# A change to a kernel

A Trainium2 kernel in raw Bass for eight cores. Each change is traced through the code before it is run; then its result is given, and at the end why.

## The inputs

From the reference program:

~~~python
D_MODEL = 2048
BATCH = 2
SEQ = 8192
DEPTH = 1
DEC_BATCH = 128
DEC_SEQ = 4
PAST_LEN = 16384
PAGE_SIZE = 128
HEAD_DIM = 64
N_HEADS = D_MODEL // (2 * HEAD_DIM)
N_KV_HEADS = 4
GROUP = N_HEADS // N_KV_HEADS
ATT_W = N_HEADS * HEAD_DIM
KV_W = N_KV_HEADS * HEAD_DIM
WINDOW = 128
BLOCK = WINDOW
D_CONV = D_MODEL // 2
CONV_W = 31
N_BRANCH = 2
D_FF = 4 * D_MODEL
IN_W = ATT_W + 2 * KV_W + 2 * D_CONV + N_BRANCH * D_MODEL
EPS = 1e-6
NEG = -1e30
ATTN_SCALE = HEAD_DIM ** -0.5
kernel_name = "hybrid_swa_sink_conformer_gated_decode_step"
def setup_inputs(seed: int = 0) -> dict:
    key = jax.random.key(seed)
    ks = jax.random.split(key, 24)
    f32 = jnp.float32
    def nrm(k, shape, scale):
        return jax.random.normal(k, shape, f32) * scale
    return {
        "x_prompt": nrm(ks[0], (BATCH, SEQ, D_MODEL), 1.0),
        "x_sample": nrm(ks[1], (DEC_BATCH, DEC_SEQ, D_MODEL), 1.0),
        "cache_k": nrm(ks[2], (DEPTH, DEC_BATCH, WINDOW, N_KV_HEADS, HEAD_DIM), 1.0),
        "cache_v": nrm(ks[3], (DEPTH, DEC_BATCH, WINDOW, N_KV_HEADS, HEAD_DIM), 1.0),
        "state_conv": nrm(ks[4], (DEPTH, DEC_BATCH, CONV_W - 1, D_CONV), 0.5),
        "norm1_g": 1.0 + nrm(ks[5], (DEPTH, D_MODEL), 0.02),
        "w_in": nrm(ks[6], (DEPTH, D_MODEL, IN_W), D_MODEL ** -0.5),
        "b_gate": nrm(ks[7], (DEPTH, N_BRANCH * D_MODEL), 0.01),
        "sink": nrm(ks[8], (DEPTH, N_HEADS), 0.5),
        "w_attn_o": nrm(ks[9], (DEPTH, ATT_W, D_MODEL), ATT_W ** -0.5),
        "conv_w": nrm(ks[10], (DEPTH, CONV_W, D_CONV), CONV_W ** -0.5),
        "conv_b": nrm(ks[11], (DEPTH, D_CONV), 0.01),
        "cln_g": 1.0 + nrm(ks[12], (DEPTH, D_CONV), 0.02),
        "cln_b": nrm(ks[13], (DEPTH, D_CONV), 0.01),
        "w_conv_o": nrm(ks[14], (DEPTH, D_CONV, D_MODEL), D_CONV ** -0.5),
        "w_out": nrm(ks[15], (DEPTH, D_MODEL, D_MODEL), D_MODEL ** -0.5),
        "norm2_g": 1.0 + nrm(ks[16], (DEPTH, D_MODEL), 0.02),
        "w_up": nrm(ks[17], (DEPTH, D_MODEL, D_FF), D_MODEL ** -0.5),
        "w_down": nrm(ks[18], (DEPTH, D_FF, D_MODEL), D_FF ** -0.5),
        "norm_f_g": 1.0 + nrm(ks[19], (D_MODEL,), 0.02),
    }
~~~

## The kernel

This version passes the check below. Parts that the changes do not touch are left out, as marked.

~~~python
import numpy as np
from contextlib import ExitStack
from dataclasses import dataclass
import concourse.bass as bass
import concourse.mybir as mybir
from concourse.bass_utils import run_bass_kernel_spmd
F32 = mybir.dt.float32
BF16 = mybir.dt.bfloat16
AF = mybir.ActivationFunctionType
ALU = mybir.AluOpType
AX = mybir.AxisListType
D = 2048
DFF = 8192
EPS = 1e-6
NEG = 1e30
SCALE = 0.125
NCORES = 8
NTOK = 2112
GROUPS = [dict(nb=5, b0=0, halo=128, samp=0), dict(nb=6, b0=5, halo=0, samp=0), dict(nb=5, b0=11, halo=0, samp=64)]
TMAX = 768
V_G1, V_G2, V_GF, V_BG, V_CB, V_LG, V_LB, V_SK, V_SS, V_N = 0, 16, 32, 48, 80, 88, 96, 104, 120, 121
class Done:
    def __init__(self, sem, step=1):
        self.sem, self.step, self.n, self.at = sem, step, 0, {}
    def out(self, *key):
        self.n += self.step
        self.at[key] = self.n
        return self.sem, self.step
    def of(self, *key):
        return self, self.at.get(key, 0)
    def all(self):
        return self, self.n
class Counting:
    def wait_ge(self, sem, v):
        return self
    def then_inc(self, sem, v):
        return self
    def matmul(self, **k):
        return self
    def transpose(self, **k):
        return self
    def activation(self, **k):
        return self
    def copy(self, **k):
        return self
    def memset(self, **k):
        return self
    def tensor_copy(self, **k):
        return self
    def tensor_tensor(self, **k):
        return self
    def tensor_scalar(self, **k):
        return self
    def scalar_tensor_tensor(self, **k):
        return self
    def tensor_reduce(self, **k):
        return self
    def copy_predicated(self, **k):
        return self
    def reciprocal(self, **k):
        return self
    def dma_start(self, **k):
        return self
class Engine:
    def __init__(self, e):
        self.e, self.seen = e, {}
    def wait_ge(self, done, v):
        if self.seen.get(id(done), 0) < v:
            self.seen[id(done)] = v
            self.e.wait_ge(done.sem, v)
# ... lines 71 to 89 left out
def build():
    nc = bass.Bass("TRN2", target_bir_lowering=False)
    es = ExitStack()
    with es:
        def din(name, shape, dt=F32):
            return nc.dram_tensor(name, list(shape), dt, kind="ExternalInput").ap()
        def dout(name, shape, dt=F32):
            return nc.dram_tensor(name, list(shape), dt, kind="ExternalOutput").ap()
# ... lines 98 to 107 left out
        vecs = din("vecs", [128, V_N])
# ... lines 109 to 117 left out
        uscr = nc.dram_tensor("uscr", [3, 8, 128, 800], BF16, kind="Internal").ap()
        sscr = nc.dram_tensor("sscr", [8, 128, 560], BF16, kind="Internal").ap()
        def sb(name, shape, dt):
            return es.enter_context(nc.sbuf_tensor(name, list(shape), dt))
        N_ = sb("N", [128, 16 * TMAX], BF16)
        R2 = sb("R2", [128, 16 * TMAX], F32)
        MIX = sb("MIX", [128, 12800], BF16)
        GT = sb("GT", [128, 6400], F32)
        wsl = [sb(f"w{i}", [128, 16, 512], BF16) for i in range(3)]
        TMP = sb("TMP", [128, 2304], F32)
        AT = sb("AT", [128, 4128], BF16)
        PTn = [sb(f"PTn{i}", [128, 128], BF16) for i in range(2)]
        ring = [sb(f"ring{i}", [128, 384], F32) for i in range(2)]
        wd = [sb(f"wd{i}", [128, 32, 32], BF16) for i in range(2)]
        vec = sb("vec", [128, V_N], F32)
# ... lines 133 to 139 left out
        RS = sb("RS", [128, TMAX], F32)
# ... lines 141 to 145 left out
        ps = [es.enter_context(nc.psum_tensor(f"ps{i}", [128, 512], F32)) for i in range(8)]
        psb = [p[:, :].bitcast(BF16) for p in ps]
        def done(name, step=1):
            return Done(es.enter_context(nc.semaphore(name)), step)
        MM, AC, VE, PO = done("pe_sums"), done("act_tiles"), done("dve_tiles"), done("pool_tiles")
# ... lines 151 to 158 left out
        L_X = [done(f"land_X{i}", 16) for i in range(4)]
# ... lines 160 to 163 left out
        r2f = R2[:, :]
# ... lines 165 to 171 left out
        PT = AT[:, 2080:2080 + 2048]
# ... lines 173 to 185 left out
        def mk(g):
            G = Grp()
# ... lines 188 to 209 left out
            def view(nk, c):
                nonlocal o
                v = r2b[:, o:o + nk * c].rearrange("p (k c) -> p k c", c=c)
                o += nk * c
                return v
# ... lines 215 to 245 left out
                G.Kc, G.vca, G.vcb = KcT, vca, vcb
                G.kS = G.kT[:, :, 128 + G.TP:128 + G.TP + 64].rearrange("p k (t q b) -> p k t q b", t=4, q=8)
            G.L = G.TP + 28
            size = (4 * G.L + (2048 if G.SA else 0)) * 2
            G.nX = min(4, 25600 // size)
            G.X, G.XS = [], []
            for i in range(G.nX):
                a = i * size // 2
                G.X.append(mxb[:, a:a + 4 * G.L].rearrange("p (g c) -> p g c", c=G.L))
                G.XS.append(mxb[:, a + 4 * G.L:a + 4 * G.L + 2048].rearrange("p (g r b) -> p g r b", g=4, b=16) if G.SA else None)
            G.nwd = 5 if G.SA else 8
            G.wd = wd + [gtf[:, 3328 + 512 * j + (1536 if G.SA else 0):3840 + 512 * j + (1536 if G.SA else 0)].bitcast(BF16)
                         .rearrange("p (a b) -> p a b", b=32) for j in range(G.nwd - 2)]
# ... lines 259 to 263 left out
        Gs = [mk(g) for g in range(len(GROUPS))]
        def stores_over(G, span):
            if G.g == 0:
                return []
            two = 4 * Gs[G.g - 1].NM
            return [L_y[j] for j in range(8) if span[0] < two * (j + 1) and two * j < span[1]]
        slabs = []
        for G in Gs:
# ... lines 272 to 281 left out
        def put(kind, G=None, **k):
            it = It(kind, G, **k)
            plan.append(it)
            return it
        def take(r, by, *key):
            at[r] = (at.get(r, -1) + 1) % len(rings[r])
            b = rings[r][at[r]]
            old = held.get(b)
            held[b] = (by, key)
            return b, old
        def slab():
            here[0] += 1
            put("slab", i=here[0])
        def dense(kind, G, by, *key, **k):
            b, free = take("d", by, *key)
            it = put(kind, G, i=here[0], b=b, free=free, **k)
            slab_last[here[0]] = (kind, G.g, it.a, it.m, it.c)
            return it
        nst = [0]
        acc = {}
        def stat(it, which):
            key = (it.G.g, which, it.c)
            it.free2 = acc.get(key)
            if it.free2 is None:
                acc[key] = (AC, ("sq0",) + key)
            else:
                it.n = nst[0]
                nst[0] += 1
                acc[key] = (PO, ("acc", it.n))
            G = it.G
            G.summed[which, it.c] = acc[key]
        nring = [0]
        def run(main, side=None, per=1.0):
            credit = 0.0
            for _ in main:
                credit += per
                while side is not None and credit >= 1.0:
                    credit -= 1.0
                    if next(side, "end") == "end":
                        side = None
            return side
        def drain(g):
            if g is not None:
                for _ in g:
                    pass
        def norm_first(G):
            put("xs_load", G)
            for x in range(2):
                b, free = take("d", AC, "rs", G.g, x)
                put("xs_sq", G, c=x, b=b, free=free)
                put("rstd1", G, c=x, b=b)
                for k in range(16):
                    put("xs_row", G, c=x, m=k)
# ... lines 335 to 348 left out
        def norm_apply(G):
            put("xa", G, m=0, a=1)
            put("xa", G, m=1, a=1)
            yield
            for k in range(16):
                put("xa_row", G, m=k)
                if k + 2 < 16:
                    put("xa", G, m=k + 2, a=1)
                yield
        def ua_stage(G, hf):
            slab()
            for m in range(4):
                for c in range(2):
                    dense("ua", G, AC, "ua", G.g, hf, m, c, a=hf, m=m, c=c)
                    yield
        def ub_stage(G, hf):
            slab()
            if hf == 0:
                put("ub0", G)
            for m in range(4):
                for c in range(2):
                    dense("ub", G, AC, "tu", G.g, hf, m, c, a=hf, m=m, c=c, n=nring[0])
                    nring[0] += 1
                    yield
            put("us", G, a=hf)
        def kv_stage(G):
# ... lines 375 to 386 left out
            put("kv1", G)
        def q_stage(G, hf):
            slab()
            for m in range(4):
                for c in range(2):
                    dense("q", G, VE, "q", G.g, hf, m, c, a=hf, m=m, c=c)
                    yield
        def conv_stage(G):
            for ch in range(G.nwd):
                put("wd", G, m=ch)
            yield
            for ch in range(G.nX):
                put("X", G, m=ch)
            yield
            for ch in range(8):
                got = [take("C", AC, "c", G.g, ch, j) for j in range(len(G.segs))]
                put("conv", G, m=ch, bs=tuple(b for b, _ in got), frees=tuple(f for _, f in got))
                if ch + G.nX < 8:
                    put("X", G, m=ch + G.nX)
                if ch + G.nwd < 8:
                    put("wd", G, m=ch + G.nwd)
                put("conv_out", G, m=ch, bs=tuple(b for b, _ in got))
                if ch:
                    put("csum", G, m=ch - 1)
                yield
            put("csum", G, m=7)
            yield
            two = []
            for c in range(2):
                b, free = take("C", AC, "lnM", G.g, c)
                b2, free2 = take("C", VE, "lnV", G.g, c)
                two.append(put("ln_sum", G, c=c, b=b, free=free, b2=b2, free2=free2))
            yield
            for c in range(2):
                put("ln_stat", G, c=c, b=two[c].b, b2=two[c].b2)
            yield
            tiles = [(ch, c) for c in range(2) for ch in range(8)]
            for k in range(16 + 4):
                if k < 16:
                    put("ln_e", G, m=tiles[k][0], c=tiles[k][1], n=k)
                if 0 <= k - 2 < 16:
                    put("ln_r", G, m=tiles[k - 2][0], c=tiles[k - 2][1], n=k - 2)
                if 0 <= k - 4 < 16:
                    put("ln", G, m=tiles[k - 4][0], c=tiles[k - 4][1])
                if k % 2:
                    yield
        def att_stage(G):
            if G.SA:
                put("kc", G)
                put("vs8", G)
            units = []
            for a in range(2):
                if a == 1 and G.SA:
                    units += [("s", p) for p in range(8)]
                units += [("p", i, a) for i in range(G.nb)]
            n = len(units)
            G.nu = n
            G.units = units
            for k in range(n + 3):
                x = units[k] if k < n else None
                if 0 <= k - 2 < n:
                    put("att_n" if units[k - 2][0] == "p" else "smp_n", G, m=k - 2, u=units[k - 2])
                if x and x[0] == "p":
                    b, free = take("S", AC, "cs", G.g, k, 0)
                    b2, free2 = take("S", AC, "cs", G.g, k, 1)
                    fresh = k < 2 or units[k - 1][0] == "s" or units[k - 2][0] == "s" or units[k - 2][2] != x[2]
                    put("att_s1", G, m=k, u=x, b=b, free=free, b2=b2, free2=free2, flag=fresh)
                elif x:
                    b, free = take("S", VE, "sa", G.g, k, 0)
                    b2, free2 = take("S", VE, "sa", G.g, k, 1)
                    put("smp_s", G, m=k, u=x, b=b, free=free, b2=b2, free2=free2)
                if x is None or x[0] == "p":
                    yield
                if x and x[0] == "p":
                    b, free = take("S", VE, "cp", G.g, k, 0)
                    b2, free2 = take("S", VE, "cp", G.g, k, 1)
                    put("att_s0", G, m=k, u=x, b=b, free=free, b2=b2, free2=free2)
                if 0 <= k - 3 < n:
                    y = units[k - 3]
                    if y[0] == "p":
                        flag = k % 2 == 1
                        b, free = take("O", AC if flag else VE, "ya", G.g, y[2], y[1])
                        put("att_v", G, m=k - 3, u=y, b=b, free=free, flag=flag)
                    else:
                        b, free = take("O", VE, "ya", G.g, 0, "s", y[1])
                        put("smp_v", G, m=k - 3, u=y, b=b, free=free)
                if 0 <= k - 2 < n:
                    y = units[k - 2]
                    if y[0] == "p":
                        b, free = take("T", VE, "pt", G.g, k - 2)
                        put("att_t", G, m=k - 2, u=y, b=b, free=free)
                    else:
                        b, free = take("T", AC, "pt", G.g, k - 2)
                        put("smp_t", G, m=k - 2, u=y, b=b, free=free)
                if 0 <= k - 1 < n:
                    put("att_e" if units[k - 1][0] == "p" else "smp_e", G, m=k - 1, u=units[k - 1])
                if k + 1 < n and units[k + 1] == ("s", 0):
                    put("qc", G)
                yield
        def gate_stage(G, cb, which):
            slab()
            for m in range(4):
                for c in range(2):
                    dense("gate", G, AC, "gate", G.g, which, cb, m, c, a=cb * 2 + which, m=m, c=c)
                    yield
        def mix_stage(G, cb, side=None):
            slab()
            if cb == 0:
                for m in range(4):
                    for c in range(2):
                        dense("ao", G, VE, "ao", G.g, cb, m, c, a=cb, m=m, c=c)
                        yield
                drain(side)
                for c in range(2):
                    for m in range(4):
                        dense("co", G, VE, "co", G.g, cb, m, c, a=cb, m=m, c=c)
                        yield
            else:
                for m in range(4):
                    for c in range(2):
                        dense("ao", G, VE, "ao", G.g, cb, m, c, a=cb, m=m, c=c)
                        dense("co", G, VE, "co", G.g, cb, m, c, a=cb, m=m, c=c)
                        yield
        def fin_stat(G, c, which):
            b, free = take("d", AC, "root", G.g, which, c)
            put("root", G, a=which, c=c, b=b, free=free)
        def out_stage(G):
            for m in (0, 1, 2, 3, 12, 13, 14, 15):
                put("xr", G, m=m)
            for cb in (1, 2, 0, 3):
                slab()
                for mm_ in range(4):
                    m = cb * 4 + mm_
                    for c in range(2):
                        stat(dense("out", G, VE, "h", G.g, m, c, m=m, c=c), 0)
                        yield
# ... lines 523 to 560 left out
        def store(G, m, k, c):
            put("y", G, m=m, a=k, c=c, i=ny[0])
            ny[0] += 1
        def fin_rows(G, c, m0, m1):
            for m in range(m0, m1):
                put("fin1", G, m=m, c=c)
                if m % 4 == 3 and (m < 12 or c == 0):
                    store(G, m - 3, 4, c)
                elif m > 11 and m % 2 == 1 and c == 1:
                    store(G, m - 1, 2, c)
        def fin_stage(G):
            for c in range(2):
                fin_stat(G, c, 1)
            yield
            for m in range(16):
                put("fin", G, m=m)
                if m % 2 == 1:
                    store(G, m - 1, 2, -1)
                yield
# ... lines 580 to 582 left out
        for G in Gs:
# ... lines 584 to 588 left out
            run(q_stage(G, 0))
            rings["d"] = list(range(4))
            conv = conv_stage(G)
            next(conv)
            att = att_stage(G)
            na = 4 * G.nb + 6 + (8 if G.SA else 0)
            for st_ in (q_stage(G, 1), ub_stage(G, 0), ua_stage(G, 1), ub_stage(G, 1)):
                att = run(st_, att, na / 32 + 0.001)
                if st_.__name__ == "ua_stage":
                    next(conv)
            drain(att)
            conv = run(gate_stage(G, 0, 0), conv, 1)
            conv = run(gate_stage(G, 0, 1), conv, 1)
            rings["d"] = list(range(8))
            run(mix_stage(G, 0, conv), conv, 1)
            for cb in range(1, 4):
                run(gate_stage(G, cb, 0))
                put("xr", G, m=3 * cb + 1)
# ... lines 607 to 629 left out
        def tensor(e):
            pe = Engine(e)
            def freed(free):
                if free:
                    pe.wait_ge(*free[0].of(*free[1]))
            def landed(it):
                pe.wait_ge(*L_w[it.i % 3].of("slab", it.i))
            def normed(G, kc, lo, n):
                for x, (l0, w) in enumerate(G.th):
                    if l0 < lo + n and lo < l0 + w:
                        pe.wait_ge(*VE.of("nT", G.g, kc, x))
            def from_n(it, out, lo, n, m):
                G, w = it.G, wsl[it.i % 3]
                freed(it.free)
                landed(it)
                for kc in range(16):
                    normed(G, kc, lo, n)
                    ins = e.matmul(out=out, lhsT=w[:, kc, m * 128:(m + 1) * 128], rhs=G.nT[:, kc, lo:lo + n],
                                   start=(kc == 0), stop=(kc == 15))
                ins.then_inc(*MM.out(it.kind, G.g, it.a, it.m, it.c))
            for it in plan:
# ... lines 651 to 681 left out
                    for kc in range(16):
                        normed(G, kc, t0, w)
                        ins = e.matmul(out=ps[it.b][0:w, 0:256], lhsT=G.nT[:, kc, t0:t0 + w],
                                       rhs=wsl[it.i % 3][:, kc, 256:512], start=(kc == 0), stop=(kc == 15))
                    ins.then_inc(*MM.out("v", G.g, 0, it.m, 0))
                elif kind == "conv":
                    i, wi = it.m % G.nX, it.m % G.nwd
                    pe.wait_ge(*L_X[i].of(G.g, it.m))
                    pe.wait_ge(*L_wd[wi].of(G.g, it.m))
                    for j, (c0, n, smp) in enumerate(G.segs):
                        freed(it.frees[j])
                        for s in range(8):
                            for g in range(4):
                                rhs = G.XS[i][:, g, 4 * s:4 * s + 4, :] if smp else G.X[i][:, g, c0 + 4 * s:c0 + 4 * s + n]
                                ins = e.matmul(out=ps[it.bs[j]][32 * g:32 * g + 32, 0:n], lhsT=G.wd[wi][:, g * 8 + s, :],
                                               rhs=rhs, start=(s == 0), stop=(s == 7))
                        ins.then_inc(*MM.out("conv", G.g, it.m, j))
                elif kind == "ln_sum":
                    c0, n = G.ch[it.c]
                    freed(it.free)
                    pe.wait_ge(*VE.of("s1", G.g, 7))
                    e.matmul(out=ps[it.b][:, 0:n], lhsT=onesC[:, :], rhs=G.S1[:, c0:c0 + n], start=True,
                             stop=True).then_inc(*MM.out("lnM", G.g, it.c))
# ... lines 705 to 835 left out
        def scalar(e):
            act = Engine(e)
            act.wait_ge(*L_vec.of("vec"))
            for it in plan:
# ... lines 840 to 888 left out
                elif kind == "k":
# ... lines 890 to 895 left out
                    e.activation(out=G.kT[:, it.m, lo + c0:lo + c0 + n], in_=ps[it.b][:, 0:n],
                                 func=AF.Copy).then_inc(*AC.out("k", G.g, it.m, it.c))
                elif kind == "kv1" and not G.last:
                    act.wait_ge(*AC.of("k", G.g, 1, 1))
                    e.copy(out=ckT[:, :, :], in_=G.kT[:, :, G.TP:G.TP + 128]).then_inc(*AC.out("ckT", G.g))
                    act.wait_ge(*VE.of("v", G.g, G.nb))
                    e.copy(out=cvt[:, :], in_=G.vt[:, G.nb, :]).then_inc(*AC.out("cvt", G.g))
                elif kind == "conv_out":
                    lo, hi = (8 + 2 * it.m) * G.NM, (10 + 2 * it.m) * G.NM
                    for x in range(2):
                        if lo < G.o_u[0] + (x + 1) * 4 * G.UW and G.o_u[0] + x * 4 * G.UW < hi:
                            act.wait_ge(*L_us[x].of(G.g))
                        if G.SA and hi > G.o_ub[0]:
                            act.wait_ge(*L_ss[x].of(G.g))
                    if G.SA:
                        act.wait_ge(*L_vs8.of(G.g))
                    for j, (c0, n, smp) in enumerate(G.segs):
                        act.wait_ge(*MM.of("conv", G.g, it.m, j))
                        e.activation(out=G.c[:, it.m, c0:c0 + n], in_=ps[it.bs[j]][:, 0:n], func=AF.Identity,
                                     bias=vec[:, V_CB + it.m:V_CB + it.m + 1]).then_inc(*AC.out("c", G.g, it.m, j))
                elif kind == "csum":
                    act.wait_ge(*AC.of("c", G.g, it.m, len(G.segs) - 1))
                    if it.m > 1:
                        act.wait_ge(*PO.of("s2", G.g, it.m - 1))
                    e.activation(out=G.S2 if it.m == 0 else G.cq, in_=G.c[:, it.m, :],
                                 func=AF.Square).then_inc(*AC.out("cq", G.g, it.m))
                elif kind == "ln_stat":
                    c0, n = G.ch[it.c]
                    act.wait_ge(*MM.of("lnM", G.g, 0))
                    act.wait_ge(*MM.of("lnM", G.g, it.c))
                    e.activation(out=G.S1[:, c0:c0 + n], in_=ps[it.b][:, 0:n],
                                 func=AF.Copy).then_inc(*AC.out("lnM", G.g, it.c))
                    act.wait_ge(*VE.of("lnV", G.g, it.c))
                    e.activation(out=G.S2[:, c0:c0 + n], in_=G.S2[:, c0:c0 + n], func=AF.Sqrt,
                                 bias=EPS).then_inc(*AC.out("lnR", G.g, it.c))
                elif kind == "ln":
                    c0, n = G.ch[it.c]
                    ch = it.m
                    for by in stores_over(G, G.o_s):
                        act.wait_ge(*by.of("y", G.g - 1))
                    act.wait_ge(*VE.of("r", G.g, ch, it.c))
                    e.activation(out=G.sT[:, ch, c0:c0 + n], in_=G.c[:, ch, c0:c0 + n], func=AF.Silu,
# ... lines 938 to 974 left out
                elif kind == "att_v" and it.flag:
                    _, i, a = it.u
                    act.wait_ge(*MM.of("pv", G.g, it.m))
                    e.activation(out=G.qT[:, a * 4:a * 4 + 4, i * 128:i * 128 + 128],
                                 in_=ps[it.b][:, :].rearrange("p (g q) -> p g q", g=4),
                                 func=AF.Copy).then_inc(*AC.out("ya", G.g, a, i))
                elif kind == "gate":
                    which, cb = it.a % 2, it.a // 2
# ... lines 983 to 985 left out
                    act.wait_ge(*MM.of("gate", G.g, it.a, it.m, it.c))
                    if cb:
                        act.wait_ge(*VE.of("mix", G.g, cb - 1, it.m, it.c))
                    elif which == 0:
                        act.wait_ge(*VE.of("u", G.g, 1, 3, 1))
                    else:
                        act.wait_ge(*MM.of("conv", G.g, 7, len(G.segs) - 1))
                    if which and cb == 0 and G.SA:
                        act.wait_ge(*L_o[2].of("u"))
                        act.wait_ge(*L_o[3].of("kv"))
                    e.activation(out=(G.gB if which else G.tA)[:, it.m, c0:c0 + n], in_=ps[it.b][:, 0:n], func=AF.Tanh,
                                 scale=0.5, bias=hbg[:, jj:jj + 1]).then_inc(*AC.out("gate", G.g, which, cb, it.m, it.c))
                elif kind in ("out", "dn"):
# ... lines 999 to 1002 left out
                    if kind == "out":
                        act.wait_ge(*VE.of("h", G.g, it.m, it.c))
                        e.activation(out=G.n2[:, it.m, c0:c0 + n], in_=hv, func=AF.Copy,
                                     scale=vec[:, V_G2 + it.m:V_G2 + it.m + 1]).then_inc(*AC.out("n2", G.g, it.m, it.c))
                    else:
                        act.wait_ge(*VE.of("hd", G.g, 3, it.m, it.c))
# ... lines 1009 to 1032 left out
        def vector(e):
# ... lines 1034 to 1039 left out
            def norm_row(G, k, x, row):
                lo, n = G.th[x]
                ve.wait_ge(*VE.of("rr", G.g, x))
                e.scalar_tensor_tensor(out=G.nT[:, k, lo:lo + n], in0=row, scalar=vec[:, V_G1 + k:V_G1 + k + 1],
                                       in1=RS[:, lo:lo + n], op0=ALU.mult,
                                       op1=ALU.mult).then_inc(*VE.out("nT", G.g, k, x))
            for it in plan:
# ... lines 1047 to 1082 left out
                elif kind == "kv0":
                    for by in stores_over(G, G.o_kv):
                        ve.wait_ge(*by.of("y", G.g - 1))
                elif kind == "v":
                    t0, w = it.u
# ... lines 1088 to 1092 left out
                elif kind == "q":
                    c0, n = G.ch[it.c]
                    for by in stores_over(G, G.o_q):
                        ve.wait_ge(*by.of("y", G.g - 1))
                    ve.wait_ge(*MM.of("q", G.g, it.a, it.m, it.c))
                    e.tensor_scalar(out=G.qT[:, it.a * 4 + it.m, c0:c0 + n], in0=ps[it.b][:, 0:n], scalar1=-SCALE,
                                    scalar2=None, op0=ALU.mult).then_inc(*VE.out("q", G.g, it.a, it.m, it.c))
                elif kind == "csum" and it.m:
                    ve.wait_ge(*AC.of("c", G.g, it.m, len(G.segs) - 1))
                    if it.m > 1:
                        ve.wait_ge(*VE.of("s1", G.g, it.m - 1))
                    e.tensor_tensor(out=G.S1, in0=G.S1 if it.m > 1 else G.c[:, 0, :], in1=G.c[:, it.m, :],
                                    op=ALU.add).then_inc(*VE.out("s1", G.g, it.m))
                elif kind == "ln_stat":
                    c0, n = G.ch[it.c]
                    q = tf[:, 1536 + 384 * it.c:1536 + 384 * it.c + n]
                    M, R = G.S1[:, c0:c0 + n], G.S2[:, c0:c0 + n]
                    ve.wait_ge(*AC.of("lnM", G.g, it.c))
                    e.tensor_tensor(out=q, in0=M, in1=M, op=ALU.mult).then_inc(*VE.out("lnq", G.g, it.c))
                    ve.wait_ge(*VE.of("lnq", G.g, it.c))
                    ve.wait_ge(*MM.of("lnV", G.g, 1))
# ... lines 1114 to 1261 left out
        def gpsimd(e):
            po = Engine(e)
            def load(j):
                if j >= 3:
                    po.wait_ge(*MM.of(*slab_last[j - 3]))
                e.dma_start(out=wsl[j % 3][:, :, :], in_=w_all[slabs[j]]).then_inc(*L_w[j % 3].out("slab", j))
            for it in plan:
# ... lines 1269 to 1284 left out
                elif kind == "xa_sq" and it.m:
                    po.wait_ge(*AC.of("xsq", G.g, it.m))
                    po.wait_ge(*PO.of("xadd", G.g, it.m - 1))
                    e.tensor_tensor(out=RS[:, 0:G.T], in0=RS[:, 0:G.T], in1=G.row[it.m % 2],
                                    op=ALU.add).then_inc(*PO.out("xadd", G.g, it.m))
                elif kind == "ub0" and G.SA:
                    for by in stores_over(G, G.o_ub):
                        po.wait_ge(*by.of("y", G.g - 1))
                    e.dma_start(out=G.ub[:, :, 0:31, :], in_=stf[:, :, :, :]).then_inc(*L_ub.out(G.g))
                elif kind == "kc":
                    for by in stores_over(G, G.o_s):
                        po.wait_ge(*by.of("y", G.g - 1))
                    po.wait_ge(*MM.of("dn", G.g - 1, 2, 15, 1))
                    e.dma_start(out=G.Kc, in_=kcf[:, :, :, :]).then_inc(*L_kc.out(G.g))
                    e.dma_start(out=G.vca, in_=cv[0:6].rearrange("b w c -> w b c")).then_inc(*L_vc.out(G.g))
                    e.dma_start(out=G.vcb, in_=cv[6:16].rearrange("b w c -> w b c")).then_inc(*L_vc.out(G.g))
                elif kind == "wd":
                    wi = it.m % G.nwd
                    if it.m >= G.nwd:
                        po.wait_ge(*MM.of("conv", G.g, it.m - G.nwd, len(G.segs) - 1))
                    elif wi < 2 and G.g:
                        po.wait_ge(*MM.of("conv", G.g - 1, 7, len(Gs[G.g - 1].segs) - 1))
                    elif G.g:
                        po.wait_ge(*MM.of("dn", G.g - 1, 3, 15, 1))
                    else:
                        po.wait_ge(*VE.of("nT", 0, 15, 1))
                    e.dma_start(out=G.wd[wi][:, :, :], in_=wdx[it.m]).then_inc(*L_wd[wi].out(G.g, it.m))
                elif kind == "csum" and it.m:
                    po.wait_ge(*AC.of("cq", G.g, it.m))
                    if it.m > 1:
                        po.wait_ge(*PO.of("s2", G.g, it.m - 1))
                    e.tensor_tensor(out=G.S2, in0=G.S2, in1=G.cq, op=ALU.add).then_inc(*PO.out("s2", G.g, it.m))
                elif kind == "ln_e" and it.n % 2 == 0:
                    c0, n = G.ch[it.c]
                    cc = G.c[:, it.m, c0:c0 + n]
                    po.wait_ge(*AC.of("lnM", G.g, it.c))
                    e.tensor_tensor(out=cc, in0=cc, in1=G.S1[:, c0:c0 + n],
                                    op=ALU.subtract).then_inc(*PO.out("e", G.g, it.m, it.c))
                elif kind == "att_s1" and it.flag:
                    if it.m >= 2:
                        po.wait_ge(*AC.of("ex", G.g, it.m - 2))
                    elif G.g:
                        po.wait_ge(*VE.of("fin", G.g - 1, 15, 1))
                    po.wait_ge(*VE.of("cst"))
                    for hh in range(2):
                        kv = 2 * it.u[2] + hh
# ... lines 1331 to 1339 left out
                elif (kind == "out" or kind == "dn" and it.a == 3) and it.free2:
                    c0, n = G.ch[it.c]
                    q = 1536 + 384 * (it.n % 2)
                    S = G.S[:, c0:c0 + n]
                    po.wait_ge(*it.free2[0].of(*it.free2[1]))
                    po.wait_ge(*AC.of("sq", it.n))
                    e.tensor_tensor(out=S, in0=S, in1=tf[:, q:q + n], op=ALU.add).then_inc(*PO.out("acc", it.n))
        def sync(e):
            sp = Engine(e)
            e.dma_start(out=vec[:, :], in_=vecs[:, :]).then_inc(*L_vec.out("vec"))
            for it in plan:
# ... lines 1351 to 1358 left out
                elif kind == "xa":
                    lo = G.off + 128
                    if it.a == 0 and it.m < 2:
                        sp.wait_ge(*MM.of("pv", G.g - 1, Gs[G.g - 1].nu - 1))
                        if G.g > 1:
                            sp.wait_ge(*VE.of("nT", G.g - 1, 14 + it.m, 1))
                    elif it.a == 0:
                        sp.wait_ge(*(AC.of("xsq", G.g, 0) if it.m == 2 else PO.of("xadd", G.g, it.m - 2)))
                    elif it.m < 2:
                        sp.wait_ge(*PO.of("xadd", G.g, 14 + it.m))
                    else:
                        sp.wait_ge(*VE.of("nT", G.g, it.m - 2, 1))
                    e.dma_start(out=G.row[it.m % 2], in_=xm[it.m, :, lo:lo + G.T]).then_inc(*L_xa[it.m % 2].out(G.g, it.a, it.m))
                elif kind == "us":
                    hs = slice(it.a * 4, it.a * 4 + 4)
                    sp.wait_ge(*VE.of("u", G.g, it.a, 3, 1))
                    if not G.HL:
                        sp.wait_ge(*AC.of("u0", G.g))
                    e.dma_start(out=uscr[G.g, hs, :, 0:G.UW].rearrange("k p c -> p k c"),
                                in_=G.uT[:, hs, :]).then_inc(*L_us[it.a].out(G.g))
                    if G.SA:
                        sp.wait_ge(*L_ub.of(G.g))
                        e.dma_start(out=sscr[hs].rearrange("k p c -> p k c"),
                                    in_=G.ub[:, hs, :, :].rearrange("p k r b -> p k (r b)")).then_inc(*L_ss[it.a].out(G.g))
                        if it.a == 1:
                            e.dma_start(out=u_o[:, :, :], in_=ut).then_inc(*L_o[2].out("u"))
                elif kind == "kv1" and G.SA:
                    sp.wait_ge(*AC.of("kst", 1))
                    sp.wait_ge(*VE.of("vst", G.nb + 1))
                    e.dma_start(out=k_o[:, :, :], in_=kst).then_inc(*L_o[3].out("k"))
                    e.dma_start(out=v_o[:, :], in_=vst).then_inc(*L_o[3].out("v"))
                    e.dma_start(out=vs_o[:, :], in_=vst2[0:64, :]).then_inc(*L_o[3].out("kv"))
                elif kind == "X":
                    ch, i = it.m, it.m % G.nX
                    if ch >= G.nX:
                        sp.wait_ge(*MM.of("conv", G.g, ch - G.nX, len(G.segs) - 1))
                    elif G.g:
                        sp.wait_ge(*MM.of("dn", G.g - 1, 2, 15, 1))
                    else:
                        sp.wait_ge(*VE.of("nT", 0, 15, 1))
                    sp.wait_ge(*L_us[ch // 4].of(G.g))
                    if G.SA:
                        sp.wait_ge(*L_ss[ch // 4].of(G.g))
                    for tap in range(4):
                        e.dma_start(out=G.X[i][32 * tap:32 * tap + 32, :, :],
# ... lines 1404 to 1441 left out
        for G in Gs:
            def quad(x, j, bufs=(mxf, gtf)):
                o = (x * 2 + j % 2) * 1536
                return bufs[j // 2][:, o:o + 1536]
            G.quad = quad
        assert Gs[0].T == 768
        for G in Gs:
            G.ya_by = {}
        for it in plan:
# ... lines 1451 to 1456 left out
        for by in every:
# ... lines 1458 to 1460 left out
            def _(e):
                tensor(e)
            @block.scalar
            def _(e):
                scalar(e)
            @block.vector
            def _(e):
                vector(e)
            @block.gpsimd
            def _(e):
                gpsimd(e)
            @block.sync
            def _(e):
                sync(e)
    return nc
def _prep_inputs(x_prompt, x_sample, cache_k, cache_v, state_conv, norm1_g, w_in, b_gate, sink,
# ... lines 1477 to 1481 left out
    vecs = np.zeros((128, V_N), np.float32)
    vecs[:, V_G1:V_G1 + 16] = fm(norm1_g[0], 16)
    vecs[:, V_G2:V_G2 + 16] = fm(norm2_g[0], 16)
    vecs[:, V_GF:V_GF + 16] = fm(norm_f_g, 16)
    vecs[:, V_BG:V_BG + 32] = fm(b_gate[0], 32)
    vecs[:, V_CB:V_CB + 8] = fm(conv_b[0], 8)
    vecs[:, V_LG:V_LG + 8] = fm(cln_g[0], 8)
    vecs[:, V_LB:V_LB + 8] = fm(cln_b[0], 8)
    sk = f(sink)[0]
    vecs[:, V_SK:V_SK + 16] = np.broadcast_to(sk[None, :], (128, 16))
    vecs[:, V_SS] = np.repeat(sk.reshape(2, 2, 4).transpose(1, 0, 2).reshape(16), 8)
    cwp = np.zeros((32, 1024), np.float32)
    cwp[1:32] = f(conv_w)[0]
    cwp = cwp.reshape(8, 4, 8, 4, 32)
    wdx = np.zeros((8, 4, 32, 4, 8, 32), np.float32)
    for co in range(32):
# ... lines 1498 to 1577 left out
~~~

## The check

Each version is built for the chip and then run in the instruction-level simulator with its race detector on. The run must end, and the outputs must be finite and agree with the reference within bounds. A version can fail by a data race, a semaphore race, a deadlock, NaN or inf, wrong values, a read of memory that it has not written, or a refusal by the build. The simulator fills memory that was never written with NaN and refuses most reads of bytes that still belong to an earlier tile.

## Change 1, to the kernel above

~~~diff
--- before.py
+++ after.py
@@ -18,7 +18,7 @@
 NTOK = 2112
 GROUPS = [dict(nb=5, b0=0, halo=128, samp=0), dict(nb=6, b0=5, halo=0, samp=0), dict(nb=5, b0=11, halo=0, samp=64)]
 TMAX = 768
-V_G1, V_G2, V_GF, V_BG, V_CB, V_LG, V_LB, V_SK, V_SS, V_N = 0, 16, 32, 48, 80, 88, 96, 104, 120, 121
+V_G1, V_G2, V_GF, V_BG, V_CB, V_LG, V_LB, V_SK, V_SS, V_CW, V_N = 0, 16, 32, 48, 80, 88, 96, 104, 120, 121, 183
 class Done:
     def __init__(self, sem, step=1):
         self.sem, self.step, self.n, self.at = sem, step, 0, {}
@@ -249,6 +249,10 @@
             size = (4 * G.L + (2048 if G.SA else 0)) * 2
             G.nX = min(4, 25600 // size)
             G.X, G.XS = [], []
+            G.dc = [] if G.SA else [2, 3]
+            G.pc = list(range(8)) if G.SA else [0, 1, 5, 6, 7, 4]
+            G.co = G.pc + G.dc
+            G.dacc = [r2f[:, G.o_s[0] // 2 + j * G.TP:G.o_s[0] // 2 + (j + 1) * G.TP] for j in range(len(G.dc))]
             for i in range(G.nX):
                 a = i * size // 2
                 G.X.append(mxb[:, a:a + 4 * G.L].rearrange("p (g c) -> p g c", c=G.L))
@@ -320,6 +324,14 @@
                     if next(side, "end") == "end":
                         side = None
             return side
+        def beside(main, side, per):
+            credit = 0.0
+            for _ in main:
+                credit += per
+                while side is not None and credit >= 1.0:
+                    credit -= 1.0
+                    next(side, None)
+                yield
         def drain(g):
             if g is not None:
                 for _ in g:
@@ -392,24 +404,31 @@
                     dense("q", G, VE, "q", G.g, hf, m, c, a=hf, m=m, c=c)
                     yield
         def conv_stage(G):
-            for ch in range(G.nwd):
-                put("wd", G, m=ch)
+            def weights(p):
+                if p < len(G.pc):
+                    put("wd", G, m=G.pc[p], n=p)
+            def inputs(p):
+                if p < len(G.pc):
+                    put("X", G, m=G.pc[p], n=p)
+            for p in range(G.nwd):
+                weights(p)
             yield
-            for ch in range(G.nX):
-                put("X", G, m=ch)
+            for p in range(G.nX):
+                inputs(p)
             yield
-            for ch in range(8):
-                got = [take("C", AC, "c", G.g, ch, j) for j in range(len(G.segs))]
-                put("conv", G, m=ch, bs=tuple(b for b, _ in got), frees=tuple(f for _, f in got))
-                if ch + G.nX < 8:
-                    put("X", G, m=ch + G.nX)
-                if ch + G.nwd < 8:
-                    put("wd", G, m=ch + G.nwd)
-                put("conv_out", G, m=ch, bs=tuple(b for b, _ in got))
-                if ch:
-                    put("csum", G, m=ch - 1)
+            for p, ch in enumerate(G.co):
+                if ch in G.dc:
+                    put("conv_out", G, m=ch)
+                else:
+                    got = [take("C", AC, "c", G.g, ch, j) for j in range(len(G.segs))]
+                    put("conv", G, m=ch, n=p, bs=tuple(b for b, _ in got), frees=tuple(f for _, f in got))
+                    inputs(p + G.nX)
+                    weights(p + G.nwd)
+                    put("conv_out", G, m=ch, bs=tuple(b for b, _ in got))
+                if p:
+                    put("csum", G, m=G.co[p - 1], n=p - 1)
                 yield
-            put("csum", G, m=7)
+            put("csum", G, m=G.co[7], n=7)
             yield
             two = []
             for c in range(2):
@@ -429,6 +448,11 @@
                 if 0 <= k - 4 < 16:
                     put("ln", G, m=tiles[k - 4][0], c=tiles[k - 4][1])
                 if k % 2:
+                    yield
+        def tap_stage(G):
+            for k in range(31):
+                for j in range(2):
+                    put("tap", G, m=k, n=j)
                     yield
         def att_stage(G):
             if G.SA:
@@ -592,12 +616,16 @@
             next(conv)
             att = att_stage(G)
             na = 4 * G.nb + 6 + (8 if G.SA else 0)
-            for st_ in (q_stage(G, 1), ub_stage(G, 0), ua_stage(G, 1), ub_stage(G, 1)):
+            taps = tap_stage(G) if G.dc else None
+            for st_ in (q_stage(G, 1), ub_stage(G, 0)):
                 att = run(st_, att, na / 32 + 0.001)
+            for st_ in (ua_stage(G, 1), ub_stage(G, 1)):
+                att = run(beside(st_, taps, 1.5), att, na / 32 + 0.001)
                 if st_.__name__ == "ua_stage":
                     next(conv)
             drain(att)
-            conv = run(gate_stage(G, 0, 0), conv, 1)
+            conv = run(beside(gate_stage(G, 0, 0), taps, 6), conv, 1)
+            drain(taps)
             conv = run(gate_stage(G, 0, 1), conv, 1)
             rings["d"] = list(range(8))
             run(mix_stage(G, 0, conv), conv, 1)
@@ -685,7 +713,7 @@
                                        rhs=wsl[it.i % 3][:, kc, 256:512], start=(kc == 0), stop=(kc == 15))
                     ins.then_inc(*MM.out("v", G.g, 0, it.m, 0))
                 elif kind == "conv":
-                    i, wi = it.m % G.nX, it.m % G.nwd
+                    i, wi = it.n % G.nX, it.n % G.nwd
                     pe.wait_ge(*L_X[i].of(G.g, it.m))
                     pe.wait_ge(*L_wd[wi].of(G.g, it.m))
                     for j, (c0, n, smp) in enumerate(G.segs):
@@ -909,16 +937,23 @@
                             act.wait_ge(*L_ss[x].of(G.g))
                     if G.SA:
                         act.wait_ge(*L_vs8.of(G.g))
+                    if G.dc and lo < G.o_u[0] + 4 * G.UW and G.o_u[0] + 2 * G.UW < hi or it.m in G.dc:
+                        act.wait_ge(*VE.of("tap", G.g, 1, 30))
                     for j, (c0, n, smp) in enumerate(G.segs):
-                        act.wait_ge(*MM.of("conv", G.g, it.m, j))
-                        e.activation(out=G.c[:, it.m, c0:c0 + n], in_=ps[it.bs[j]][:, 0:n], func=AF.Identity,
+                        if it.m in G.dc:
+                            act.wait_ge(*VE.of("tap", G.g, G.dc.index(it.m), 30))
+                            sums = G.dacc[G.dc.index(it.m)][:, c0:c0 + n]
+                        else:
+                            act.wait_ge(*MM.of("conv", G.g, it.m, j))
+                            sums = ps[it.bs[j]][:, 0:n]
+                        e.activation(out=G.c[:, it.m, c0:c0 + n], in_=sums, func=AF.Identity,
                                      bias=vec[:, V_CB + it.m:V_CB + it.m + 1]).then_inc(*AC.out("c", G.g, it.m, j))
                 elif kind == "csum":
                     act.wait_ge(*AC.of("c", G.g, it.m, len(G.segs) - 1))
-                    if it.m > 1:
-                        act.wait_ge(*PO.of("s2", G.g, it.m - 1))
-                    e.activation(out=G.S2 if it.m == 0 else G.cq, in_=G.c[:, it.m, :],
-                                 func=AF.Square).then_inc(*AC.out("cq", G.g, it.m))
+                    if it.n > 1:
+                        act.wait_ge(*PO.of("s2", G.g, it.n - 1))
+                    e.activation(out=G.S2 if it.n == 0 else G.cq, in_=G.c[:, it.m, :],
+                                 func=AF.Square).then_inc(*AC.out("cq", G.g, it.n))
                 elif kind == "ln_stat":
                     c0, n = G.ch[it.c]
                     act.wait_ge(*MM.of("lnM", G.g, 0))
@@ -989,7 +1024,7 @@
                     elif which == 0:
                         act.wait_ge(*VE.of("u", G.g, 1, 3, 1))
                     else:
-                        act.wait_ge(*MM.of("conv", G.g, 7, len(G.segs) - 1))
+                        act.wait_ge(*MM.of("conv", G.g, G.pc[-1], len(G.segs) - 1))
                     if which and cb == 0 and G.SA:
                         act.wait_ge(*L_o[2].of("u"))
                         act.wait_ge(*L_o[3].of("kv"))
@@ -1097,12 +1132,27 @@
                     ve.wait_ge(*MM.of("q", G.g, it.a, it.m, it.c))
                     e.tensor_scalar(out=G.qT[:, it.a * 4 + it.m, c0:c0 + n], in0=ps[it.b][:, 0:n], scalar1=-SCALE,
                                     scalar2=None, op0=ALU.mult).then_inc(*VE.out("q", G.g, it.a, it.m, it.c))
-                elif kind == "csum" and it.m:
+                elif kind == "tap":
+                    acc, u = G.dacc[it.n], G.uT[:, G.dc[it.n], it.m + 2:it.m + 2 + G.TP]
+                    w = vec[:, V_CW + 31 * it.n + it.m:V_CW + 31 * it.n + it.m + 1]
+                    if it.m == 0:
+                        for by in stores_over(G, G.o_s):
+                            ve.wait_ge(*by.of("y", G.g - 1))
+                        if not G.HL:
+                            ve.wait_ge(*AC.of("u0", G.g))
+                        ve.wait_ge(*VE.of("u", G.g, 0, G.dc[it.n], 1))
+                        e.tensor_scalar(out=acc, in0=u, scalar1=w, scalar2=None,
+                                        op0=ALU.mult).then_inc(*VE.out("tap", G.g, it.n, 0))
+                    else:
+                        ve.wait_ge(*VE.of("tap", G.g, it.n, it.m - 1))
+                        e.scalar_tensor_tensor(out=acc, in0=u, scalar=w, in1=acc, op0=ALU.mult,
+                                               op1=ALU.add).then_inc(*VE.out("tap", G.g, it.n, it.m))
+                elif kind == "csum" and it.n:
                     ve.wait_ge(*AC.of("c", G.g, it.m, len(G.segs) - 1))
-                    if it.m > 1:
-                        ve.wait_ge(*VE.of("s1", G.g, it.m - 1))
-                    e.tensor_tensor(out=G.S1, in0=G.S1 if it.m > 1 else G.c[:, 0, :], in1=G.c[:, it.m, :],
-                                    op=ALU.add).then_inc(*VE.out("s1", G.g, it.m))
+                    if it.n > 1:
+                        ve.wait_ge(*VE.of("s1", G.g, it.n - 1))
+                    e.tensor_tensor(out=G.S1, in0=G.S1 if it.n > 1 else G.c[:, G.co[0], :], in1=G.c[:, it.m, :],
+                                    op=ALU.add).then_inc(*VE.out("s1", G.g, it.n))
                 elif kind == "ln_stat":
                     c0, n = G.ch[it.c]
                     q = tf[:, 1536 + 384 * it.c:1536 + 384 * it.c + n]
@@ -1299,21 +1349,21 @@
                     e.dma_start(out=G.vca, in_=cv[0:6].rearrange("b w c -> w b c")).then_inc(*L_vc.out(G.g))
                     e.dma_start(out=G.vcb, in_=cv[6:16].rearrange("b w c -> w b c")).then_inc(*L_vc.out(G.g))
                 elif kind == "wd":
-                    wi = it.m % G.nwd
-                    if it.m >= G.nwd:
-                        po.wait_ge(*MM.of("conv", G.g, it.m - G.nwd, len(G.segs) - 1))
+                    wi = it.n % G.nwd
+                    if it.n >= G.nwd:
+                        po.wait_ge(*MM.of("conv", G.g, G.pc[it.n - G.nwd], len(G.segs) - 1))
                     elif wi < 2 and G.g:
-                        po.wait_ge(*MM.of("conv", G.g - 1, 7, len(Gs[G.g - 1].segs) - 1))
+                        po.wait_ge(*MM.of("conv", G.g - 1, Gs[G.g - 1].pc[-1], len(Gs[G.g - 1].segs) - 1))
                     elif G.g:
                         po.wait_ge(*MM.of("dn", G.g - 1, 3, 15, 1))
                     else:
                         po.wait_ge(*VE.of("nT", 0, 15, 1))
                     e.dma_start(out=G.wd[wi][:, :, :], in_=wdx[it.m]).then_inc(*L_wd[wi].out(G.g, it.m))
-                elif kind == "csum" and it.m:
-                    po.wait_ge(*AC.of("cq", G.g, it.m))
-                    if it.m > 1:
-                        po.wait_ge(*PO.of("s2", G.g, it.m - 1))
-                    e.tensor_tensor(out=G.S2, in0=G.S2, in1=G.cq, op=ALU.add).then_inc(*PO.out("s2", G.g, it.m))
+                elif kind == "csum" and it.n:
+                    po.wait_ge(*AC.of("cq", G.g, it.n))
+                    if it.n > 1:
+                        po.wait_ge(*PO.of("s2", G.g, it.n - 1))
+                    e.tensor_tensor(out=G.S2, in0=G.S2, in1=G.cq, op=ALU.add).then_inc(*PO.out("s2", G.g, it.n))
                 elif kind == "ln_e" and it.n % 2 == 0:
                     c0, n = G.ch[it.c]
                     cc = G.c[:, it.m, c0:c0 + n]
@@ -1370,8 +1420,8 @@
                         sp.wait_ge(*VE.of("nT", G.g, it.m - 2, 1))
                     e.dma_start(out=G.row[it.m % 2], in_=xm[it.m, :, lo:lo + G.T]).then_inc(*L_xa[it.m % 2].out(G.g, it.a, it.m))
                 elif kind == "us":
-                    hs = slice(it.a * 4, it.a * 4 + 4)
-                    sp.wait_ge(*VE.of("u", G.g, it.a, 3, 1))
+                    hs = slice(it.a * 4, it.a * 4 + (2 if G.dc and it.a == 0 else 4))
+                    sp.wait_ge(*VE.of("u", G.g, it.a, hs.stop - 4 * it.a - 1, 1))
                     if not G.HL:
                         sp.wait_ge(*AC.of("u0", G.g))
                     e.dma_start(out=uscr[G.g, hs, :, 0:G.UW].rearrange("k p c -> p k c"),
@@ -1389,9 +1439,9 @@
                     e.dma_start(out=v_o[:, :], in_=vst).then_inc(*L_o[3].out("v"))
                     e.dma_start(out=vs_o[:, :], in_=vst2[0:64, :]).then_inc(*L_o[3].out("kv"))
                 elif kind == "X":
-                    ch, i = it.m, it.m % G.nX
-                    if ch >= G.nX:
-                        sp.wait_ge(*MM.of("conv", G.g, ch - G.nX, len(G.segs) - 1))
+                    ch, i = it.m, it.n % G.nX
+                    if it.n >= G.nX:
+                        sp.wait_ge(*MM.of("conv", G.g, G.pc[it.n - G.nX], len(G.segs) - 1))
                     elif G.g:
                         sp.wait_ge(*MM.of("dn", G.g - 1, 2, 15, 1))
                     else:
@@ -1487,6 +1537,8 @@
     vecs[:, V_CB:V_CB + 8] = fm(conv_b[0], 8)
     vecs[:, V_LG:V_LG + 8] = fm(cln_g[0], 8)
     vecs[:, V_LB:V_LB + 8] = fm(cln_b[0], 8)
+    for j in range(2):
+        vecs[:, V_CW + 31 * j:V_CW + 31 * j + 31] = f(conv_w)[0][:, 256 + 128 * j:384 + 128 * j].T
     sk = f(sink)[0]
     vecs[:, V_SK:V_SK + 16] = np.broadcast_to(sk[None, :], (128, 16))
     vecs[:, V_SS] = np.repeat(sk.reshape(2, 2, 4).transpose(1, 0, 2).reshape(16), 8)
~~~

### Trace

1. The diff, hunk by hunk.
 - V_CW=121 and V_N=183: `vec` and `vecs` gain 62 columns, 248 bytes per partition.
 - mk: G.dc=[2,3] without samples, G.pc=[0,1,5,6,7,4], G.co=pc+dc, G.dacc as two fp32 slices of R2 at G.o_s.
 - `beside`: a generator that interleaves a side stream.
 - conv_stage: slots by position p, channel tile by G.pc[p]; csum gets n.
 - tap_stage: 62 items (31 taps, two tiles).
 - Main loop: taps beside `ua_stage(G, 1)`, `ub_stage(G, 1)` and the first gate stage.
 - PE conv: X and wd slots from it.n.
 - ACT: conv_out waits for taps and may read dacc; csum is keyed by n; the gate waits for G.pc[-1].
 - DVE: tap instructions; csum by n.
 - Pool: wd and csum by n.
 - SP: us a=0 stores two tiles instead of four; X takes its slot from it.n.
 - Host: conv_w columns 256..511 go into vecs.

2. New columns and weights. V_CW+31*1+30 = 182, the last of 183 columns. The host writes 31 columns from a [31,128] slice transposed to [128,31], so shapes match. The vec load covers the whole tensor. VectorE waits on the vec load in left-out lines at most; that cannot be read here. The 248-byte growth is small and the SBUF total cannot be formed from the printed allocations.

3. Legality of the tap. `tensor_scalar` reads bf16 uT with a [128,1] fp32 scalar, and `scalar_tensor_tensor` has in1=acc and out=acc in fp32 SBUF. All operands start at partition 0, and the Trainium skill asks that two SBUF inputs start in one quadrant. Output and in1 coincide exactly, so there is no shifted overlap. Each tap waits for the previous tap of its own tile, which covers the same-engine read-after-write. Legal.

4. Tap window. Tap k reads uT columns k+2 .. k+2+TP. The last, k=30, ends at 32+TP. UW is set in left-out lines; uscr's 800 columns are consistent with 768+32, but the exact figure is not printed. No finding.

5. Overwriting u by c. Can conv_out write c over uT tiles 2 and 3 while taps read them? The store no longer covers those tiles, so L_us[0] does not protect them. The added test has span o_u+2*UW .. o_u+4*UW, exactly tiles 2 and 3, and waits for ("tap", g, 1, 30). Item order for each k is j=0 then j=1, so that count also includes ("tap", g, 0, 30). This closes. The dacc read is likewise preceded by the tap wait.

6. Position-keyed csum. n=0 is tile 0: ACT squares into S2. n=1 is tile 1: S1 = c[0]+c[1], with G.co[0]=0. A middle trip, n=4, is tile 7. n=7 is tile 3, and ln_sum waits for ("s1", g, 7), still produced by n=7. Consistent.

7. wd slots. For groups 0 and 1, nwd=8 and pc has 6 entries, so `weights(p)` for p=6,7 does nothing, and no slot is reused. The next group's wait names pc[-1]=4, the last conv in plan order. Closed. The gate's wait for tile 4 has the same footing.

8. X order on SP, first trips. Group 0 has samp=0, halo=128, nb=5, and T is asserted as 768. With TP=640, L=668, size=5344 and 25600//5344=4; with TP=768, size=6368 and the result is again 4. So nX=4 on either reading. `inputs(0..3)` puts X for tiles 0, 1, 5, 6. Previously these were 0, 1, 2, 3.

9. When are those four placed? `next(conv)` before attention runs to the first yield, after the wd items. The next `next(conv)` is under `if st_.__name__ == "ua_stage":`, right after `run(beside(st_, taps, 1.5), att, ...)`. st_ is still the ua generator, so the test holds. Thus the four X items enter plan after ua_stage(G,1) and before any item of ub_stage(G,1). The loop tuple is `(ua_stage(G, 1), ub_stage(G, 1))`.

10. What do they wait for? SP runs `sp.wait_ge(*L_us[ch // 4].of(G.g))`. Tiles 0 and 1: L_us[0], incremented by the a=0 store, put at the end of `ub_stage(G, 0)`, earlier in plan. Satisfied. Tile 5: 5 // 4 = 1, so L_us[1]. Its only printed producer is the "us" item with a=1, put by `put("us", G, a=hf)` at the end of ub_stage(G,1), later in plan.

11. Is that producer on another queue? The "us" branch stands in `sync(e)`, as does "X". Both are issued by SP in plan order. SP would stand at L_us[1] >= 16 before it reaches the dma_start whose completion supplies that 16. The Trainium skill states that semaphore waits for DMAs happen on the issuing sequencer before dispatch, so the later store cannot overtake the wait.

12. Could the wait be vacuous, with of() giving 0? `Done.of` returns 0 for an absent key, and `Engine.wait_ge` would then skip it. But tensor(e) waits on VE counts such as ("nT", ...) produced by vector(e), so the values must exist before real emission. The Counting class, with a dma_start method, is for that counting pass. The lines around `for it in plan` near the end and `for by in every` are partly left out; the cross-engine waits of the passing code need the keys filled. In group 0 the value for L_us[1] is then 16.

13. Could an earlier increment meet it? In group 0 L_us[1] starts with no store before it, and its one increment of 16 belongs to the stuck store. No other printed line touches it. The old order had tiles 0..3 in these slots, all with ch//4=0, and tiles 4 and up were put in the conv loop, after ub_stage(G,1). The reorder to pc breaks exactly that.

14. Consequence. SP stops in group 0 after X for tile 1. X for tiles 5 and 6 never load, so PE stops at conv position 2 on L_X[2]. ACT, DVE and Pool stop behind it.

15. Remaining places. The us a=0 wait becomes ("u", g, 0, 1, 1), which covers tiles 0 and 1 in m-major order. dacc lies at o_s behind the stores_over waits; the later silu writes to sT follow ACT's reads of dacc through the csum, ln_sum and r chain. In the sample group dc is empty and pc is 0..7, so its order is as before.

16. Weighing. Steps 9 to 13 give a self-wait on one in-order queue, independent of timing and met in the first group. Nothing printed fails ahead of it with certainty. The forecast is a hang.

Verdict before the run: it deadlocks (chance of passing: 3 in 100).

### Result

The version deadlocked.

~~~text
DeadlockException: Deadlock detected!
simulate(): machine quiescent with 5 timeline(s) still parked — deadlock:
  Core 0: SP waits for an instruction of its own.
  Core 0: SP is stuck at I-34992 (EventSemaphore, just before kernel.py:1453): stored_u1 (Sem120) is 0 and must be >= 16. SP I-35002 (DMACopy, kernel.py:1427) would add 16, but comes 10 instructions after this wait, on the same engine; 2 more instructions would add to it.
  Core 0: DVE is stuck at I-29496 (EventSemaphore, just before kernel.py:1154): act_tiles (Sem101) is 162 and must be >= 164. ACT I-26312 (Activation, kernel.py:949) would add 1, but comes 2 instructions after I-26310, where ACT is stuck; 1413 more instructions would add to it.
  Core 0: PE is stuck at I-1615 (EventSemaphore, just before kernel.py:724): land_X2 (Sem137) is 0 and must be >= 64. SP I-34993 (DMACopy, kernel.py:1453) would add 16, but comes 1 instruction after I-34992, where SP is stuck; 7 more instructions would add to it.
  Core 0: PL is stuck at I-33836 (EventSemaphore, just before kernel.py:1366): act_tiles (Sem101) is 162 and must be >= 165. ACT I-26312 (Activation, kernel.py:949) would add 1, but comes 2 instructions after I-26310, where ACT is stuck; 1413 more instructions would add to it.
  Core 0: ACT is stuck at I-26310 (EventSemaphore, just before kernel.py:949): stored_u1 (Sem120) is 0 and must be >= 16. SP I-35002 (DMACopy, kernel.py:1427) would add 16, but comes 10 instructions after I-34992, where SP is stuck; 2 more instructions would add to it.
~~~

## Trying a fix

Steps 9 to 13 found this fault: SP's I-34992 waits for stored_u1 >= 16, and I-35002, its supplier, is 10 instructions later. PE's land_X2 wait and ACT's stored_u1 wait follow. Second-half X items must be placed after `ub_stage(G, 1)`; moving only them keeps both G.pc and DVE taps.

~~~diff
--- before.py
+++ after.py
@@ -415,6 +415,10 @@
             yield
             for p in range(G.nX):
-                inputs(p)
+                if G.pc[p] < 4:
+                    inputs(p)
             yield
+            for p in range(G.nX):
+                if G.pc[p] >= 4:
+                    inputs(p)
             for p, ch in enumerate(G.co):
                 if ch in G.dc:
~~~

The generator resumes beside the first gate stage, after the a=1 store is planned, so the X items for tiles 5 and 6 wait for an earlier SP instruction. Slots and landing counts keep their position order, and no space is added. The remaining risk is a fault the hang hid: a tap wait on ACT against DVE's csum order, the placement of dacc in R2, or the tap window, all partly resting on left-out lines. These make a pass likely rather than certain. Chance of passing: 77 in 100.

The patched version passed the check.

The pass confirms the order: with X items for tiles 5 and 6 planned after the a=1 store, SP no longer waits for itself, and no second fault showed in the simulator; the patched version was not run on a chip. The patch cures the fault. It gives up only the early placing of those two X items per group without samples; the DVE taps and `G.pc` stay. The forecast's doubts about left-out lines did not come true.

## Why change 1 failed

The rule is that a wait must not stand ahead, on its own in-order queue, of an instruction whose increment it needs to reach its count. The Trainium skill says that a DMA's semaphore wait happens on the issuing sequencer before dispatch, so a later store on SP cannot overtake it.

In the passing kernel the early X items were tiles 0 to 3 at most, all on L_us[0], whose store was already planned. A chip (not run) would hang too, since the code puts both the wait and the store on one SP stream.

The trace in hindsight. The verdict before the run was right. Steps 9 to 11 decided it: plan position, L_us[1], and one SP queue. Step 14 is false in one part: it says that PE stops on L_X[2] and "ACT, DVE and Pool stop behind it". ACT is parked on stored_u1 itself, before an activation in conv_out; DVE and PL stop on act_tiles, which ACT feeds. The result settles step 12: the wait is real, with value 16. It fits step 13 on increments: stored_u1 is still 0 at the stop. Step 13's "No other printed line touches it" holds for increments only, since conv_out on ACT also waits on L_us[x]. Steps 2 and 4 leave the vec wait and the value of UW to left-out lines; the patched version's pass fits both.

To carry over. When a change reorders the items that a fixed-length prefetch loop issues, recompute for each early item which semaphore its wait selects, and check that the producer does not stand behind that wait, either later on the same in-order queue or through waits on other queues.
